# A change to a kernel

A Trainium2 kernel in raw Bass. Each change is traced through the code before it is run; then its result is given, and at the end why.

## The inputs

From the reference program:

~~~python
D_MODEL = 1024
BATCH = 1
SEQ = 256
DEPTH = 1
HEAD_DIM = 64
MOBA_HEADS = 8
MOBA_WIDTH = MOBA_HEADS * HEAD_DIM
MOBA_BLOCK = 256
MOBA_TOPK = 3
MOBA_Q_CHUNK = 16
DIFF_HEADS = 4
DIFF_QK_DIM = HEAD_DIM
DIFF_V_DIM = 2 * HEAD_DIM
DIFF_WIDTH = DIFF_HEADS * DIFF_V_DIM
MIX_WIDTH = MOBA_WIDTH + DIFF_WIDTH
IN_SPLITS = (MOBA_WIDTH, MOBA_WIDTH, MOBA_WIDTH,
             DIFF_HEADS * 2 * DIFF_QK_DIM, DIFF_HEADS * 2 * DIFF_QK_DIM, DIFF_WIDTH)
IN_COLS = sum(IN_SPLITS)
ATTN_Q_BLOCK = 128
ROPE_THETA = 10000.0
EPS = 1e-6
NEG_INF = -1e30
PEER_HEADS = 8
PEER_NKEYS = 128
PEER_EXPERTS = PEER_NKEYS * PEER_NKEYS
PEER_DK = 256
PEER_HALF = PEER_DK // 2
PEER_TOPK = 16
PEER_TOK_CHUNK = 128
MEM_LEN = 256
N_BRANCH = 3
MIX_W = D_MODEL // 2
CONV_K = 3
SB_HEADS = 8
SB_HEAD_DIM = MIX_W // SB_HEADS
SB_BLOCK = 128
RET_HEADS = 4
RET_HEAD_DIM = MIX_W // RET_HEADS
RET_CHUNK = 128
XA_HEADS = 4
XA_HEAD_DIM = D_MODEL // XA_HEADS
D_FF = 4 * D_MODEL
ROPE_BASE = 10000.0
def setup_inputs(seed=0):
    out = dict(first_inputs(seed))
    for name, value in second_inputs(seed + 1).items():
        if name != "x":
            out[name + "_2"] = value
    return out
def setup_inputs(seed=0):
    import zlib
    import numpy as np
    out = dict(_drawn_inputs(seed))
    spreads = {}
    factors = {'attn_norm': 3.49,
     'q_norm_moba': 6.968,
     'k_norm_moba': 8.0,
     'q_norm_diff': 8.0,
     'k_norm_diff': 8.0,
     'lambda_k1': 183.936,
     'lambda_q2': 7.039,
     'lambda_k2': 8.0,
     'moba_out_gain': 7.491,
     'diff_out_gain': 8.0,
     'ffn_norm': 8.0,
     'norm_mix_g_2': 3.257,
     'b_gate_2': 8.0,
     'conv_b_2': 7.764,
     'ret_norm_g_2': 8.0,
     'norm_xa_g_2': 8.0,
     'norm_mem_g_2': 8.0,
     'norm_mlp_g_2': 16.607,
     'final_g_2': 21.632,
     'lambda_q1': 64.0}
    for name, (base, spread) in spreads.items():
        noise = np.random.default_rng([zlib.crc32(name.encode()), seed]).standard_normal(out[name].shape)
        drawn = base * np.exp(spread * noise) if base else spread * noise
        out[name] = __import__('jax').numpy.asarray(drawn.astype(out[name].dtype))
    for name, factor in factors.items():
        out[name] = (out[name] * factor).astype(out[name].dtype)
    return out
~~~

## The kernel

This version passes the check below. Parts that the changes do not touch are left out, as marked.

~~~python
from contextlib import ExitStack
import numpy as np
import concourse.bass as bass
from concourse import mybir
F32 = mybir.dt.float32
F32R = mybir.dt.float32r
U32 = mybir.dt.uint32
ALU = mybir.AluOpType
ACT = mybir.ActivationFunctionType
AX = mybir.AxisListType.X
P = 128
D = 1024
KT = D // P
T = 256
TT = T // P
# ... lines 16 to 20 left out
SC = 384
# ... lines 22 to 47 left out
STREAM = [("w_in", 24), ("xk", 4), ("w_out", 8), ("query", 16), ("xv0", 4), ("xv1", 4), ("xk_late", 4),
          ("in_nat", 20), ("in_sqk", 8), ("in_conv", 12), ("in_gate", 24), ("branch", 12), ("w_o", 8),
          ("xq", 8), ("xo", 8), ("mlp_up", 32), ("mlp_down", 32)]
FIRST = {}
N_CHUNKS = 0
for _name, _n in STREAM:
    FIRST[_name] = N_CHUNKS
# ... lines 55 to 75 left out
LAST = {_name: FIRST[_name] + _n - 1 for _name, _n in STREAM}
BEFORE = {"ffn": "w_out", "mix": "xk_late", "xa": "w_o", "mlp": "xo", "final": "mlp_down"}
HALVES = {"mix": [(0, 0), (1, 0), (0, 1), (1, 1)]}
for _name in ("ffn", "xa", "mlp", "final"):
    HALVES[_name] = [(0, 0), (0, 1), (1, 0), (1, 1)]
NORMS = ["attn", "mem", "ffn", "mix", "xa", "mlp", "final"]
UNSCALED = ("attn", "ffn", "xa", "mlp")
SUMS = {_name: sorted(_parts, key=lambda part: part[1]) if _name in UNSCALED else _parts
        for _name, _parts in HALVES.items()}
ROPE_BANK, POWER_BANK = 5, 7
def keys_done(step):
    return sum(n for at, n in KEY_PIECES.items() if at < step)
def plan():
    order = []
    def add(key, chunk=None):
        order.append((key, chunk))
    def norm(name):
        for g in range(4):
            add((name, "hT", g))
    def natural(name, n_cols, kc, first):
        for n in range(n_cols):
            for t in range(TT):
                early = name in BEFORE.values() and n == n_cols - 1 and t == 0
                add((name, n, t), None if early else first + (n + 1) * kc - 1)
    def transposed(name, n, first):
        for c in range(n):
            add((name, c), first + 2 * c + 1)
    norm("attn")
# ... lines 104 to 109 stand in the diff
                add(("xk", n), FIRST["xk"] + 2 * n + 1)
        if step in KEY_PIECES:
            add(None, FIRST["xk"] + keys_done(step + 1) // KT - 1)
# ... lines 113 to 127 stand in the diff
        add(("mixT", g))
    for n in range(2):
        for t in range(TT):
            early = n == 1 and t == 0
            add(("w_out", n, t), None if early else FIRST["w_out"] + (7 if n else 5))
    for g in MIX_ORDER[2:]:
        add(("mixT", g))
    norm("ffn")
    for kind, h in QUERY_ORDER:
        add((kind, h), FIRST["query"] + 2 * h + 1 if kind == "query" else None)
    for h in range(AHEAD_HEADS, PEER_H):
        add(("query", h), FIRST["query"] + 2 * h + 1)
        add(("sub", h))
    for n in range(2):
        for key, chunk in values(n):
            add(key, chunk)
    for n in range(2):
        add(("xk_late", n), FIRST["xk_late"] + 2 * n + 1)
    for q in range(2):
        add(("mixh", 0, q))
    add(("in_nat", 0, 0))
    for t in range(TT):
        for half in range(2):
            add(("y", t, half))
    for q in range(2):
        add(("mixh", 1, q))
    add(("in_nat", 0, 1), FIRST["in_nat"] + 3)
    for n in range(1, 5):
# ... lines 156 to 180 left out
    for n in range(3):
        for c in range(2):
            for half in range(2):
                add(("branch", n, c, half), FIRST["branch"] + 4 * n + 2 * c + half)
    natural("w_o", 2, 4, FIRST["w_o"])
    norm("xa")
    transposed("xq", 4, FIRST["xq"])
    for h in range(4):
        add(("xs", h))
    for h in range(5):
        if h < 4:
            add(("xpT", h))
        if h > 0:
            add(("xo_h", h - 1))
    natural("xo", 2, 4, FIRST["xo"])
    norm("mlp")
    transposed("mlp_up", 16, FIRST["mlp_up"])
    natural("mlp_down", 2, 16, FIRST["mlp_down"])
    table, results, last, turn, uses = {}, 0, -1, 0, [0] * 8
    for key, chunk in order:
        if key is None:
            last = chunk
            continue
        last = chunk if chunk is not None else last
        results += chunk is None and key[0] != "y"
        if key[0] == "y":
            bank = 4 + 2 * key[1] + key[2]
        else:
            among = key[0] in ("query", "sub", "xv", "xk_late") or key in (("mixh", 0, 0), ("mixh", 0, 1), ("in_nat", 0, 0))
            first = key[0] == "w_in" or key[:2] == ("attn", "hT")
            heads = key[0] in ("score", "pT", "pv") or key in (("qkT", 0, 1), ("qkT", 1, 1))
            bank = turn % (4 if among else ROPE_BANK if first else KEY_BANK if heads else 8)
            if key[0] == "xk":
                bank = KEY_BANK + key[1]
            else:
                turn = bank + 1
        table[key] = ((bank, uses[bank]), chunk, results, last)
        uses[bank] += 1
# ... lines 219 to 224 stand in the diff
DVE_CHUNKS = [FIRST["w_in"] + c for c in (3, 5, 9, 13, 17, 21)]
def sums_before(name, t):
    count = sum(len(HALVES.get(m, "tt")) for m in NORMS[:NORMS.index(name)])
    if name not in HALVES:
        return count + t + 1
    return count + 1 + max(i for i, (_, tile) in enumerate(SUMS[name]) if tile == t)
def maps_of(unit):
    return [unit] if unit < 8 else [8 + 2 * (unit - 8), 9 + 2 * (unit - 8)]
HEAD_ORDER = [8, 0, 9, 1, 10, 2, 11, 3, 4, 5, 6, 7]
MAP_ORDER = [m for unit in HEAD_ORDER for m in maps_of(unit)]
MIX_ORDER = [2, 3, 0, 1]
TURN_ORDER = [(2, 0), (3, 0), (0, 0), (1, 0), (2, 1), (3, 1), (0, 1), (1, 1)]
KEY_PIECES = {step: n for step, n in zip(range(3, 12), (4, 4, 3, 4, 3, 4, 3, 4, 3))}
# ... lines 238 to 244 stand in the diff
    keys = []
    for name in ("attn", "mem", "mixT", "ffn", "mix", "reT", "sbT", "xa", "xo_h", "mlp"):
        if name == "mix":
            keys += [("mixh", t, q) for t in range(TT) for q in range(2)]
        elif name in NORMS:
            keys += [(name, "hT", g) for g in range(4)]
        else:
            keys += [(name, g) for g in (MIX_ORDER if name == "mixT" else range(2 if name in ("reT", "sbT") else 4))]
    return {key: i + 1 for i, key in enumerate(keys)}
def build(nc, x_in, mem_in, stream, sub_keys, experts, ffn_rows, c1_in, c2_in, c3_in, fg_in, out):
    at = plan()
    with ExitStack() as ctx:
        sems = {}
        def S(name):
            if name not in sems:
                sems[name] = ctx.enter_context(nc.semaphore(name))
            return sems[name]
        start = -(-nc.sbuf_base // 128) * 128
        place = [0]
        def tensor_at(name, shape, dtype, off):
            return nc.alloc_sbuf_tensor_at(name, [P] + shape, dtype, offset=start + 4 * off)
        def tensor(name, shape, dtype=F32):
            off = place[0]
            place[0] += -(-int(np.prod(shape)) // 8) * 8
            assert start + 4 * place[0] <= nc.sbuf_usable_end
            return tensor_at(name, shape, dtype, off)
        def line(words):
            place[0] = -(-place[0] // 32) * 32 + words
# ... lines 273 to 277 left out
        hT_at = place[0]
# ... lines 279 to 285 left out
        arena_at = place[0]
# ... lines 287 to 311 left out
        rstd = {m: stats(TT) for m in NORMS}
# ... lines 313 to 318 left out
        proj1 = [tiles(A(2048 + 1024 * g, 1024)) for g in range(6)]
        t1, t2 = A(9728, 128), A(10240, 1024)
        qkT = [A(11264 + 1024 * g, 1024).rearrange("p (h t) -> p h t", h=4) for g in range(4)]
# ... lines 322 to 325 left out
        pT = A(22784, 12 * SC).rearrange("p (m n) -> p m n", m=12)
# ... lines 327 to 331 left out
        hd_ss = [stats(16) for _ in range(4)]
# ... lines 333 to 397 left out
        def take(eng, key):
            (bank, _), chunk, results, _ = at[key]
            if key[0] == "y":
                eng.wait_ge(S("y_done"), 2 * key[1] + key[2] + 1)
            elif chunk is None:
                eng.wait_ge(result_done, results)
            else:
                eng.wait_ge(chunk_done, chunk + 1)
# ... lines 406 to 430 left out
        def nat_keys(name):
            if name == "y":
                return [(("y", t, half), t, slice(512 * half, 512 * half + 512))
                        for t in range(TT) for half in range(2)]
            return [((name, n, t), t, slice(512 * n, 512 * n + 512)) for n in range(2) for t in range(TT)]
        ADDED = {"ffn": "w_out", "mix": "y", "xa": "w_o", "mlp": "xo", "final": "mlp_down"}
        seq = {m: i for i, m in enumerate(NORMS)}
# ... lines 438 to 441 left out
        def _(sp):
# ... lines 443 to 457 left out
        def _(pe):
# ... lines 459 to 466 left out
            def natural(name, kc, n, lhs, first, ready=None):
                out_t = [open_bank(pe, (name, n, t)) for t in range(TT)]
                def pair(i, t):
                    for kk in range(2):
                        k = 2 * i + kk
                        mm = product(out_t[t][:, :], [part[:, t * P:(t + 1) * P] for part in lhs(k)],
                                     weight(first + n * kc + i, slice(kk * 512, (kk + 1) * 512)),
                                     k == 0, k == 2 * kc - 1)
                    return mm
                tail = RING if at[(name, n, 0)][1] is None else 0
                for i in range(kc - tail):
                    wait_weight(first + n * kc + i)
                    if ready:
                        ready(i)
                    for t in range(TT):
                        mm = pair(i, t)
                    mm.then_inc(chunk_done, 1)
                if tail:
                    for i in range(kc - tail, kc):
                        wait_weight(first + n * kc + i)
                        mm = pair(i, 0)
                    mm.then_inc(result_done, 1)
                    for i in range(kc - tail, kc):
                        pair(i, 1).then_inc(chunk_done, 1)
# ... lines 491 to 502 left out
            def keep_busy(bank, n):
                for _ in range(n):
# ... lines 505 to 507 left out
                keep_busy(bank, busy)
                if ready:
                    pe.wait_ge(*ready)
                for i, part in enumerate(parts):
                    mm = pe.transpose(bank[:, i * P:(i + 1) * P], part, ident)
                mm.then_inc(result_done, 1)
            def norm(name, src):
                four = [open_bank(pe, (name, "hT", g)) for g in range(4)]
                for t in range(TT):
                    if name == "attn":
                        pe.wait_ge(S(f"x_loaded{t}"), 16)
                    elif name in UNSCALED:
                        for key, tile, _ in nat_keys(ADDED[name]):
                            if tile == t:
                                wait_evacuated(pe, key)
                    else:
                        pe.wait_ge(S("xn_ready"), 2 * scaled_seq[name] + t + 1)
                    for g in range(4):
                        for i in range(2):
                            k = 2 * g + i
                            mm = pe.transpose(four[g][:, i * T + t * P:i * T + (t + 1) * P],
                                              src[:, t, k * P:(k + 1) * P], ident)
                        if t == TT - 1:
                            mm.then_inc(result_done, 1)
            def normed(name):
                return lambda g: wait_evacuated(pe, (name, "hT", g))
            def h_(k):
                return hT[k]
            def h_1(k):
# ... lines 537 to 550 stand in the diff
                bank = open_bank(pe, ("score", m))
                keep_busy(bank, busy)
                for g in (q, k):
                    wait_evacuated(pe, ("qkT", g, pair // 2))
                pe.matmul(bank[:, 0:P], qkT[q][r:r + 64, pair, 0:P], qkT[k][r:r + 64, pair, 0:P],
# ... lines 556 to 561 stand in the diff
                turn(("pT", u), [pm[:, m, i * P:(i + 1) * P] for i in range(3)], busy, ready)
            def attend(key, probs, v, w):
                bank = open_bank(pe, key)
                pe.matmul(bank[:, 0:w], probs[:, 0:P], v[0], start=True, stop=True)
                pe.matmul(bank[:, w:2 * w], probs[:, P:2 * P], v[0], start=True, stop=False)
                pe.matmul(bank[:, w:2 * w], probs[:, 2 * P:SC], v[1], start=False, stop=True)\
                  .then_inc(result_done, 1)
            for t in range(TT):
                wait_evacuated(pe, ("w_in", 4, t))
                wait_evacuated(pe, ("w_in", 5, t))
            xk_banks = {}
            def memory(piece):
                i, k = piece // KT, piece % KT
                c = FIRST["xk"] + i
                if i % 2 == 0 and k == 0:
                    xk_banks[i // 2] = open_bank(pe, ("xk", i // 2))
                if k == 0:
                    wait_weight(c)
                mm = product(xk_banks[i // 2][:, i % 2 * T:(i % 2 + 1) * T], weight(c, slice(k * P, (k + 1) * P)),
                             hT[k], k == 0, k == KT - 1)
                if k == KT - 1:
                    mm.then_inc(chunk_done, 1)
# ... lines 584 to 603 stand in the diff
                    wait_evacuated(pe, ("pT", u))
                    attend(("pv", u), pT[:, u, :], [proj1[g][:, t, h * w:(h + 1) * w] for t in range(TT)], w)
            def turn_mix(half):
                for g in MIX_ORDER[2 * half:2 * half + 2]:
                    turn(("mixT", g), [att[:, t, k * P:(k + 1) * P] for k in (2 * g, 2 * g + 1) for t in range(TT)],
                         3 if g == MIX_ORDER[0] else 0, (S("att_normed"), half + 1))
            def out_pair(i, t):
                n, g = OUT_CHUNKS[i]
                for kk in range(2):
                    k = 2 * g + kk
                    mm = product(out_banks[n, t][:, :], [part[:, t * P:(t + 1) * P] for part in hT_1[k]],
                                 weight(FIRST["w_out"] + i, slice(kk * 512, (kk + 1) * 512)),
                                 k == 4, k == 3)
                return mm
            turn_mix(0)
            out_banks = {(n, t): open_bank(pe, ("w_out", n, t)) for n in range(2) for t in range(TT)}
            keep_busy(out_banks[0, 0], 4)
            for i in range(6):
                if i == PLAIN_TURNED:
                    turn_mix(1)
                wait_weight(FIRST["w_out"] + i)
                if OUT_CHUNKS[i][0] == 0:
                    wait_evacuated(pe, ("mixT", OUT_CHUNKS[i][1]))
                for t in range(TT):
                    mm = out_pair(i, t)
                mm.then_inc(chunk_done, 1)
            for i in range(6, 8):
                wait_weight(FIRST["w_out"] + i)
                mm = out_pair(i, 0)
# ... lines 633 to 671 left out
            for t in range(TT):
                y_banks = [open_bank(pe, ("y", t, half)) for half in range(2)]
# ... lines 674 to 676 left out
                for i in range(n_tile):
# ... lines 678 to 680 left out
                    if slot in CHUNK_AT:
                        i_chunk = CHUNK_AT.index(slot)
                        h, j = AHEAD_HEADS + i_chunk // 2, i_chunk % 2
                        if h >= PEER_H + 4:
# ... lines 685 to 688 left out
                            transposed_into(xk_bank[:, j * T:(j + 1) * T], FIRST["xk_late"] + 2 * n + j, None, h_)
                        elif h >= PEER_H:
# ... lines 691 to 708 left out
                    for half in range(2):
                        mm = pe.matmul(y_banks[half][:, :], diag[:, slot % DIAGS, :],
                                       rows_buf[BUFFER[slot]][:, D + 512 * half:D + 512 * half + 512],
# ... lines 712 to 721 left out
            for n in range(1, 5):
                natural("in_nat", 4, n, h_, FIRST["in_nat"])
# ... lines 724 to 785 left out
            for n in range(3):
# ... lines 787 to 789 left out
                for c in range(2):
                    for half in range(2):
                        ch = FIRST["branch"] + 4 * n + 2 * c + half
                        bank = open_bank(pe, ("branch", n, c, half))
# ... lines 794 to 800 left out
            for n in range(2):
                natural("w_o", 4, n, h_, FIRST["w_o"], (lambda g: pe.wait_ge(S("merged"), g + 1)) if n == 0 else None)
# ... lines 803 to 830 left out
            for n in range(2):
                natural("xo", 4, n, h_, FIRST["xo"], (lambda g: wait_evacuated(pe, ("xo_h", g))) if n == 0 else None)
# ... lines 833 to 835 left out
            for n in range(2):
                natural("mlp_down", 16, n, lambda k: (hid_hl[:, 0, k, :], hid_hl[:, 1, k, :]), FIRST["mlp_down"],
                        (lambda i: pe.wait_ge(S("hidden"), i + 1)) if n == 0 else None)
        @block.scalar
        def _(act):
# ... lines 841 to 855 left out
            def copy_out(key, dst, scale=1.0, n=512, last=True, src=None):
                hi_before(key)
                bank = take(act, key)
                ins = nc.scalar.activation(dst, bank[:, 0:n] if src is None else src(bank), ACT.Copy, scale=scale)
                if last:
                    ins.then_inc(evac_sem(key), 1)
# ... lines 862 to 868 left out
            def sumsq(name, src, junk, of=range(TT)):
                if name not in HALVES:
                    for t in range(TT):
                        if name == "attn":
                            act.wait_ge(S(f"x_loaded{t}"), 16)
                        nc.scalar.activation(junk[:, t, :], src[:, t, :], ACT.Square,
                                             accum_out=ss[name][:, 0, t:t + 1]).then_inc(S("sumsq"), 1)
                    return
                last = LAST[BEFORE[name]]
                hi_parts(last - 1)
                for i, (n, t) in enumerate(SUMS[name]):
                    if t not in of:
                        continue
                    hi_parts(last + 2 if name == "ffn" and n and not t else last - 1 if n == 0 and name != "mix" else last if t == 0 else last + RING - 1)
                    for key, tile, cols in nat_keys(ADDED[name]):
                        if tile == t and cols.start == 512 * n:
                            wait_evacuated(act, key)
                    cols = slice(512 * n, 512 * n + 512)
                    nc.scalar.activation(junk[:, t, cols], src[:, t, cols], ACT.Square,
                                         accum_out=ss[name][:, n, t:t + 1]).then_inc(S("sumsq"), 1)
            def sub_out(h):
                hi_before(("sub", h))
                act.wait_ge(S("rstd"), 2 * seq["ffn"] + TT)
                bank = take(act, ("sub", h))
                for t in range(TT):
                    ins = nc.scalar.activation(scores[:, h, t, :, :], bank[:, 256 * t:256 * t + 256], ACT.Copy,
                                               scale=rstd["ffn"][:, t:t + 1])
                ins.then_inc(evac_sem(("sub", h)), 1)
            def norm_out(name, gcol):
                for g in range(4):
                    ks = (2 * g, 2 * g + 1)
                    split_hi((name, "hT", g), [hT_of[name][k] for k in ks], [gcol[:, k:k + 1] for k in ks])
            act.dma_start(c1[:, :], c1_in).then_inc(S("c1_loaded"), 16)
# ... lines 902 to 917 stand in the diff
                    nc.scalar.activation(head_root[n], head_mean[n], ACT.Sqrt, scale=0.25).then_inc(S("head_roots"), 1)
                if n == 2:
                    act.wait_ge(S("mem_loaded"), 16)
                    sumsq("mem", mem, memn)
                if n == 4:
                    for t in range(TT):
                        act.wait_ge(S("rstd"), 2 * seq["mem"] + t + 1)
                        nc.scalar.activation(memn[:, t, :], mem[:, t, :], ACT.Copy, scale=rstd["mem"][:, t:t + 1])\
                          .then_inc(S("xn_ready"), 1)
            act.wait_ge(S("lam_sums"), 1)
            nc.scalar.activation(lam[:, 2:4], lam[:, 0:2], ACT.Exp).then_inc(S("lam_exp"), 1)
            def heads_out(order):
                for g, half in order:
                    copy_out(("qkT", g, half), qkT[g][:, 2 * half:2 * half + 2, :])
            heads_out(TURN_ORDER[:4])
            def exps(m):
                wait_evacuated(act, ("score", m))
                nc.scalar.activation(pm[:, m, 0:P], pm[:, m, 0:P], ACT.Exp, bias=nmax[:, 2 * m:2 * m + 1],
                                     scale=-1.0, accum_out=psums[:, 2 * m:2 * m + 1])
                nc.scalar.activation(pm[:, m, P:SC], pm[:, m, P:SC], ACT.Exp, bias=nmax[:, 2 * m + 1:2 * m + 2],
                                     scale=-1.0, accum_out=psums[:, 2 * m + 1:2 * m + 2]).then_inc(S("exps"), 1)
            def park(keys, name, n):
                for i, (key, _) in enumerate(keys):
                    piece = n if name == "xk" else 2 + n if name == "xk_late" else 4 + 2 * i + n
                    place = stage[2 + n if name == "xk_late" else n if name == "xk" else 2 + i]
                    copy_out(key, place)
                    wait_evacuated(act, key)
                    act.dma_start(kv_park[:, piece, :], place).then_inc(S("kv_parked"), 16)
            def att_square(units, cols):
                for u in units:
                    wait_evacuated(act, ("pv", u))
                nc.scalar.activation(xn[:, :, cols], att[:, :, cols], ACT.Square).then_inc(S("att_squares"), 1)
# ... lines 950 to 970 stand in the diff
            hi_parts(LAST["xk"] + RING)
            act.wait_ge(S("head_gain"), 1)
            att_square(range(8), slice(0, 512))
            for g in MIX_ORDER[:2]:
                mix_hi(g)
            for g in MIX_ORDER[2:]:
                mix_hi(g)
            act.wait_ge(S("kv_parked"), 16 * 2)
            act.dma_start(subk, sub_keys).then_inc(S("subk_loaded"), 16)
            act.dma_start(gain_rows, ffn_rows).then_inc(S("gain_loaded"), 16)
            hi_parts(LAST["w_out"])
            sumsq("ffn", xs, xn, (0,))
            norm_out("ffn", con("g_ffn"))
            sumsq("ffn", xs, xn, (1,))
            def gate_exps(u):
                act.wait_ge(S("gate_args"), u + 1)
                nc.scalar.activation(gates[:, 16 * u:16 * u + 16], best_s[:, u, :], ACT.Exp,
                                     bias=neg_best[:, u:u + 1], accum_out=gsum[:, u:u + 1])\
                  .then_inc(S("gate_exps"), 1)
            def weigh(slot, count=BATCH):
                act.wait_ge(S("dots"), slot + count)
                g = gelus[:, slot % 16:slot % 16 + count]
                own.link(nc.scalar.activation(g, dots[:, slot:slot + count], ACT.Gelu))
                act.wait_ge(S("gates_ready"), slot // PEER_K + 1)
                for i in range(slot, slot + count):
                    own.mark(nc.scalar.activation(w_slot[:, i % 16:i % 16 + 1], gelus[:, i % 16:i % 16 + 1],
                                                  ACT.Copy, scale=gates[:, i:i + 1]))
                own.sync()
# ... lines 999 to 1003 left out
            def query_out(h):
                if h >= 2:
                    wait_evacuated(act, ("sub", h - 2))
                copy_out(("query", h), queryT[:, h % 2, :, :])
# ... lines 1008 to 1025 left out
            for first, count in BATCHES:
                weigh(first, count)
                for slot in range(first, first + count):
# ... lines 1029 to 1044 left out
                    if slot == CHUNK_AT[-1] + 3:
                        hi_parts(LAST["xk_late"] + RING)
# ... lines 1047 to 1057 left out
            for n in range(5):
                for t in range(TT):
                    copy_out(("in_nat", n, t), nat2[n][:, t, :])
            for c in range(4):
                copy_out(("in_sqk", c), sqkT[:, c // 2, 2 * (c % 2):2 * (c % 2) + 2, :])
            for w in range(2):
                for hp in range(2):
                    copy_out(("rT", w, hp), rT[w][:, 2 * hp:2 * hp + 2, :])
            for q in range(2):
                hi_parts(LAST["in_sqk"] + RING + 2 * q)
# ... lines 1068 to 1071 left out
            for c in range(6):
                copy_out(("in_conv", c), cv[:, c // 2, 2 * (c % 2):2 * (c % 2) + 2, :])
# ... lines 1074 to 1085 left out
            for h in range(4):
                copy_out(("ro", h), o_ret[:, :, h * P:(h + 1) * P], n=2 * P,
# ... lines 1088 to 1093 left out
            for q in range(2):
                copy_out(("so", q), o_stick[:, :, 256 * q:256 * q + 256].rearrange("p t (h d) -> p t h d", h=4),
# ... lines 1096 to 1107 left out
            for c in range(4):
                copy_out(("xq", c), xqT[:, 2 * c:2 * c + 2, :])
# ... lines 1110 to 1118 left out
            for h in range(5):
                if h < 4:
                    copy_out(("xpT", h), xpT[:, h, :, :])
# ... lines 1122 to 1138 left out
        def _(pool):
# ... lines 1140 to 1144 left out
            def norm_tile(name, t):
                pool.wait_ge(S("sumsq"), sums_before(name, t))
                dst, first = rstd[name][:, t:t + 1], ss[name][:, 0, t:t + 1]
# ... lines 1148 to 1152 left out
                nc.gpsimd.tensor_tensor(dst, dst, minus_half[:, 0:1], ALU.pow).then_inc(S("rstd"), 1)
            def norm(name):
                if name in BEFORE:
                    lo_parts(LAST[BEFORE[name]] + (RING if name in UNSCALED else 0))
                norm_tile(name, 0)
                if name in BEFORE:
                    lo_parts(LAST[BEFORE[name]] + RING - 2)
# ... lines 1160 to 1165 left out
            def lo_parts(last):
                last = min(last, N_CHUNKS - 1)
                while made[0] <= last:
# ... lines 1169 to 1174 left out
                    elif made[0] in DVE_CHUNKS:
# ... lines 1176 to 1183 left out
            norm("attn")
            lo_parts(FIRST["w_in"] + 15)
# ... lines 1186 to 1192 left out
            lo_parts(LAST["w_out"] + 1)
            norm_tile("ffn", 0)
            lo_parts(LAST["w_out"] + 3)
            norm_tile("ffn", 1)
            lo_parts(FIRST["query"] + FIRST_LO - 1)
            def gather(slot):
# ... lines 1199 to 1205 left out
                elif b >= 11:
                    pool.wait_ge(chunk_done, LAST["xk_late"] + 1)
                elif b >= 8:
# ... lines 1209 to 1213 left out
            for slot in range(SLOTS):
                if slot in LOW_AT:
                    lo_parts(FIRST["query"] + 2 * AHEAD_HEADS + LOW_AT[slot])
                if slot == CHUNK_AT[-1] + 2 * PEER_K:
                    lo_parts(LAST["xk_late"] + RING)
# ... lines 1219 to 1228 left out
        def _(dve):
# ... lines 1230 to 1241 left out
            def scaled(name, t, src, dst):
                dve.wait_ge(S("rstd"), 2 * seq[name] + t + 1)
                v.tensor_scalar(dst[:, t, :], src[:, t, :], rstd[name][:, t:t + 1], None, ALU.mult)\
# ... lines 1245 to 1249 left out
            def add(key, t, cols):
                bank = take(dve, key)
                if key[0] == "mlp_down":
                    v.scalar_tensor_tensor(xs[:, t, cols], bank[:, :], hidden_scale[:, t:t + 1], xs[:, t, cols],
                                           ALU.mult, ALU.add).then_inc(evac_sem(key), 1)
                    return
                v.tensor_tensor(xs[:, t, cols], xs[:, t, cols], bank[:, :], ALU.add).then_inc(evac_sem(key), 1)
# ... lines 1257 to 1266 left out
            own.mark(v.tensor_scalar(head_eps, ss["attn"][:, 0, :], EPS / D, EPS * EPS, ALU.mult, ALU.add))
            norm_low("attn", con("g_attn"))
# ... lines 1269 to 1298 left out
            for g in range(4):
# ... lines 1300 to 1308 left out
                for t in range(TT):
                    bank = take(dve, ("w_in", g, t))
# ... lines 1311 to 1318 left out
                    v.tensor_tensor(o2[:, :, :, 32:64], qt[:, :, :, 0:32],
                                    sg[:, :, 32:64].unsqueeze(1).to_broadcast([P, nh, w, 32]), ALU.mult)\
                     .then_inc(evac_sem(("w_in", g, t)), 1)
                low_part(DVE_CHUNKS[2 + g])
                for t in range(TT):
                    wait_evacuated(dve, ("w_in", g, t))
                own.sync()
                for t in range(TT):
                    turned = banks[ROPE_BANK + t][:, :]
                    own.mark(v.tensor_tensor(turned, turned, t2[:, t * 512:(t + 1) * 512], ALU.add))
                dve.wait_ge(S("head_roots"), g + 1)
                own.link(v.reciprocal(head_step[g], head_root[g]))
                own.link(v.scalar_tensor_tensor(head_step[g], head_step[g], 0.25, head_mean[g], ALU.mult, ALU.mult))
                own.link(v.tensor_tensor(head_step[g], head_step[g], head_root[g], ALU.add))
                own.link(v.reciprocal(head_power[g], head_step[g]))
                for t in range(TT):
                    ins = v.tensor_tensor(proj1[g][:, t, :].rearrange("p (h n) -> p h n", n=64),
                                          banks[ROPE_BANK + t][:, :].rearrange("p (h n) -> p h n", n=64),
                                          head_power[g][:, 8 * t:8 * t + 8].unsqueeze(2).to_broadcast([P, 8, 64]),
                                          ALU.mult)
                    if t == 0:
                        own.mark(ins)
                ins.then_inc(S("roped"), 1)
            dve.wait_ge(S("lam_exp"), 1)
            own.link(v.tensor_tensor(lam[:, 4:5], lam[:, 3:4], lam[:, 2:3], ALU.subtract))
            own.link(v.tensor_scalar(lam[:, 5:6], lam[:, 4:5], -LAMBDA_INIT, None, ALU.add))
            mask = o_c2["mask"]
            a0 = att[:, :, 0:512].rearrange("p t (h n) -> p t h n", n=64)
            a1 = att[:, :, 512:1024].rearrange("p t (h n) -> p t h n", n=128)
            r0 = o_rs[:, 0:16].rearrange("p (t h) -> p t h", t=TT)
            r1 = o_rs[:, 16:24].rearrange("p (t h) -> p t h", t=TT)
# ... lines 1350 to 1356 stand in the diff
                        for t, cols in ((0, slice(0, P)), (1, slice(P, SC))):
                            ins = v.tensor_tensor_reduce(out=pm[:, m, cols], in0=bank[:, cols], in1=mask[:, cols],
                                                         scale=-0.125, scalar=3.0e38, op0=ALU.add, op1=ALU.min,
                                                         accum_out=nmax[:, 2 * m + t:2 * m + t + 1])
                        ins.then_inc(evac_sem(("score", m)), 1)
                if 1 <= step < 13:
                    u = HEAD_ORDER[step - 1]
                    a = maps_of(u)[0]
                    n = 2 * len(maps_of(u))
                    dve.wait_ge(S("exps"), MAP_ORDER.index(maps_of(u)[-1]) + 1)
                    own.link(v.reciprocal(prec[:, 2 * a:2 * a + n], psums[:, 2 * a:2 * a + n]))
                    if u >= 8:
                        own.link(v.scalar_tensor_tensor(prec[:, 2 * a + 2:2 * a + 4], prec[:, 2 * a + 2:2 * a + 4],
                                                        lam[:, 5:6], psums[:, 2 * a:2 * a + 2], ALU.mult, ALU.mult))
                        for t, cols in ((0, slice(0, P)), (1, slice(P, SC))):
                            ins = v.scalar_tensor_tensor(pm[:, a, cols], pm[:, a + 1, cols],
                                                         prec[:, 2 * a + 2 + t:2 * a + 3 + t], pm[:, a, cols],
                                                         ALU.mult, ALU.add)
                        ins.then_inc(S("diffed"), 1)
                if step == 1:
                    norm_low("mem", con("g_mem"))
                if 2 <= step < 14 and HEAD_ORDER[step - 2] in TURNED_BY_DVE:
# ... lines 1379 to 1395 stand in the diff
                    v.tensor_tensor(att[:, :, o:o + w], tiles(bank[:, 0:2 * w]),
                                    prec[:, 2 * a:2 * a + 2].unsqueeze(2).to_broadcast([P, 2, w]), ALU.mult)\
                     .then_inc(evac_sem(("pv", u)), 1)
            dve.wait_ge(S("att_squares"), 2)
            v.tensor_reduce(o_ss[:, 0:16].rearrange("p (t h) -> p t h", t=TT),
                            xn[:, :, 0:512].rearrange("p t (h n) -> p t h n", n=64), AX, ALU.add)\
             .then_inc(S("att_sums"), 1)
            for g in MIX_ORDER[:2]:
                mix_lo(g)
            dve.wait_ge(S("att_rstd"), 2)
            v.tensor_tensor(a0, a0, r0.unsqueeze(3).to_broadcast([P, 2, 8, 64]), ALU.mult)\
             .then_inc(S("att_normed"), 1)
            for g in MIX_ORDER[2:]:
                mix_lo(g)
            add_and_scale("ffn", None)
            norm_low("ffn", con("g_ffn"))
            def top16(vals, best, idx):
                own.link(v.max(best[:, 0:8], vals))
                own.mark(v.max_index(idx[:, 0:8], best[:, 0:8], vals))
                own.sync()
                own.link(v.match_replace(vals, best[:, 0:8], vals, -3.0e38))
                own.link(v.max(best[:, 8:16], vals))
                own.mark(v.max_index(idx[:, 8:16], best[:, 8:16], vals))
            def pairs(u):
                own.mark(v.tensor_copy(top_f, top_u))
                own.link(v.tensor_tensor(cand.rearrange("p (a b) -> p a b", a=16),
                                         top_s[:, 0, :].unsqueeze(2).to_broadcast([P, 16, 16]),
                                         top_s[:, 1, :].unsqueeze(1).to_broadcast([P, 16, 16]), ALU.add))
# ... lines 1424 to 1448 left out
            def select(u, part):
# ... lines 1450 to 1455 left out
                elif u == 0 and part == 2:
# ... lines 1457 to 1460 left out
                elif u == 0:
# ... lines 1462 to 1467 left out
                elif part == 2:
# ... lines 1469 to 1494 left out
            def normed_rows(t):
                dve.wait_ge(S("rstd"), 2 * seq["ffn"] + t + 1)
                own.link(v.scalar_tensor_tensor(xn[:, t, :], xs[:, t, :], rstd["ffn"][:, t:t + 1], gain_rows,
# ... lines 1498 to 1618 left out
            for n in range(3):
                for c in range(2):
                    for half in range(2):
                        key = ("branch", n, c, half)
                        k = 4 * c + 2 * half
# ... lines 1624 to 1630 left out
                        else:
                            wait_evacuated(dve, ("in_gate", (n * KT + k) // 2))
                            wait_evacuated(dve, ("branch", n - 1, c, half))
# ... lines 1634 to 1644 left out
            dve.wait_ge(S("rstd"), 2 * seq["xa"] + TT)
            own.link(v.tensor_scalar(score_scale, rstd["xa"], 1.0 / 16, None, ALU.mult))
# ... lines 1647 to 1667 left out
            dve.wait_ge(S("rstd"), 2 * seq["mlp"] + TT)
            own.link(v.tensor_tensor(hidden_scale, rstd["mlp"], rstd["mlp"], ALU.mult))
            def to_output(t):
                dve.wait_ge(S("rstd"), 2 * seq["final"] + t + 1)
                dve.wait_ge(S("fg_loaded"), 16)
                v.scalar_tensor_tensor(y_out[:, t, :], xs[:, t, :], rstd["final"][:, t:t + 1], fgain,
# ... lines 1674 to 1711 left out
def kernel(**inputs):
# ... lines 1713 to 1716 left out
    w_in, w_in_2 = a["w_in"][0], a["w_in_2"][0]
    h = 512
    cut = [w_in[:, h * i:h * i + h] for i in (0, 1, 3, 4, 2, 5)]
    seg = [w_in_2[:, h * i:h * i + h] for i in range(10)]
    cb, cc, ch, sq, sk, sv, rq, rk, rv, rg = seg
    parts = {
        "w_in": natural_chunks(np.concatenate(cut, 1)),
# ... lines 1724 to 1754 left out
    arrays = {
        "x": tokens(a["x"][0]).reshape(P, TT, D), "mem": tokens(a["mem_2"][0]).reshape(P, TT, D),
        "stream": np.concatenate([parts[name] for name, _ in STREAM]),
# ... lines 1758 to 1768 left out
    return r.results[0]["out"].reshape(1, T, D)
~~~

## The check

Each version is built for the chip and then run in the instruction-level simulator with its race detector on. The run must end, and the outputs must be finite and agree with the reference within bounds. A version can fail by a data race, a semaphore race, a deadlock, NaN or inf, wrong values, a read of memory that it has not written, or a refusal by the build. The simulator fills memory that was never written with NaN and refuses most reads of bytes that still belong to an earlier tile.

## Change 1, to the kernel above

~~~diff
--- before.py
+++ after.py
@@ -104,6 +104,9 @@
     natural("w_in", 6, 4, FIRST["w_in"])
     for g, half in TURN_ORDER[:4]:
         add(("qkT", g, half))
+    for step in range(2):
+        for m in maps_of(HEAD_ORDER[step]):
+            add(("score", m))
     for step in range(12 + 4):
         for n in range(2):
             if step in KEY_PIECES and keys_done(step) <= 16 * n < keys_done(step + 1):
@@ -113,15 +116,15 @@
         if step == 5:
             for g, half in TURN_ORDER[6:]:
                 add(("qkT", g, half))
-        if step < 12:
+        if 2 <= step < 12:
             for m in maps_of(HEAD_ORDER[step]):
                 add(("score", m))
         if step == 1:
             norm("mem")
             for g, half in TURN_ORDER[4:6]:
                 add(("qkT", g, half))
-        if 3 <= step < 15:
-            add(("pT", HEAD_ORDER[step - 3]))
+        if 2 <= step < 14:
+            add(("pT", HEAD_ORDER[step - 2]))
         if step >= 4:
             add(("pv", HEAD_ORDER[step - 4]))
     for g in MIX_ORDER[:2]:
@@ -219,6 +222,9 @@
     for g in MIX_ORDER[2:]:
         place, chunk, results, _ = table["mixT", g]
         table["mixT", g] = (place, chunk, results - 1, FIRST["w_out"] + PLAIN_TURNED - 1)
+    for g, half in TURN_ORDER[:4]:
+        place, chunk, results, _ = table["qkT", g, half]
+        table["qkT", g, half] = (place, chunk, results, LAST["w_in"] - 3)
     place, chunk, results, last = table["w_out", 1, 0]
     table["w_out", 1, 0] = (place, chunk, results + 2, last)
     return table
@@ -238,7 +244,7 @@
 KEY_BANK = 6
 TURNED_BY_DVE = (3, 5, 7)
 OUT_CHUNKS = [(0, 2), (0, 3), (1, 2), (1, 3), (0, 0), (0, 1), (1, 0), (1, 1)]
-PLAIN_TURNED = 2
+PLAIN_TURNED = 4
 def values(n):
     return [(("xv", n, t), LAST[f"xv{n}"]) for t in range(TT)]
 def split_order():
@@ -537,14 +543,12 @@
                 return hT_1[k]
             pe.wait_ge(S("c1_loaded"), 16)
             norm("attn", xs)
-            for n in range(6):
+            for n in range(5):
                 natural("w_in", 4, n, h_, FIRST["w_in"], normed("attn") if n == 0 else None)
             def turn_heads(order):
                 for g, half in order:
                     turn(("qkT", g, half), [proj1[g][:, t, p * P:(p + 1) * P]
                                             for p in (2 * half, 2 * half + 1) for t in range(TT)])
-            pe.wait_ge(S("roped"), 4)
-            turn_heads(TURN_ORDER[:4])
             def score(m, busy=0):
                 q, k = (0, 1) if m < 8 else (2, 3)
                 pair, r = m % 8 // 2, 64 * (m % 2)
@@ -556,6 +560,16 @@
                           start=True, stop=True)
                 pe.matmul(bank[:, P:SC], qkT[q][r:r + 64, pair, P:T], qkT[k][r:r + 64, pair, 0:T],
                           start=True, stop=True).then_inc(result_done, 1)
+            def among_values(i):
+                if i == 2:
+                    pe.wait_ge(S("roped"), 4)
+                    turn_heads(TURN_ORDER[:4])
+                elif i == 3:
+                    for m in maps_of(HEAD_ORDER[0]):
+                        score(m)
+            natural("w_in", 4, 5, h_, FIRST["w_in"], among_values)
+            for m in maps_of(HEAD_ORDER[1]):
+                score(m)
             def turn_probs(u, busy):
                 ready = (S("exps"), MAP_ORDER.index(u) + 1) if u < 8 else (S("diffed"), u - 7)
                 m = maps_of(u)[0]
@@ -584,20 +598,20 @@
             for step in range(16):
                 if step == 5:
                     turn_heads(TURN_ORDER[6:])
-                if step < 12:
+                if 2 <= step < 12:
                     for m in maps_of(HEAD_ORDER[step]):
-                        score(m, 4 if step == 0 and m == MAP_ORDER[0] else 0)
+                        score(m, 1)
                 if step == 1:
                     norm("mem", memn)
                     turn_heads(TURN_ORDER[4:6])
+                if 2 <= step < 14:
+                    turn_probs(HEAD_ORDER[step - 2], 2 if step >= 12 else 0)
                 if step in KEY_PIECES:
                     if keys_done(step) == 0:
                         for g in range(4):
                             normed("mem")(g)
                     for piece in range(keys_done(step), keys_done(step + 1)):
                         memory(piece)
-                if 3 <= step < 15:
-                    turn_probs(HEAD_ORDER[step - 3], 2 if step >= 12 else 0)
                 if step >= 4:
                     u = HEAD_ORDER[step - 4]
                     g, w, h = (4, 64, u) if u < 8 else (5, 128, u - 8)
@@ -902,16 +916,18 @@
             sumsq("attn", xs, xn)
             act.wait_ge(S("c1_loaded"), 16)
             norm_out("attn", con("g_attn"))
-            for n in range(6):
+            def values_out(n, t):
+                act.wait_ge(S("rstd"), 2 * seq["attn"] + t + 1)
+                copy_out(("w_in", n, t), proj1[n][:, t, :], rstd["attn"][:, t:t + 1])
+            for n in range(5):
                 for t in range(TT):
                     hi_before(("w_in", n, t))
                     bank = take(act, ("w_in", n, t))
                     if n < 4:
                         nc.scalar.activation(sq1[n][:, t * 512:(t + 1) * 512], bank[:, :], ACT.Square)\
                           .then_inc(S("squares"), 1)
-                    else:
-                        act.wait_ge(S("rstd"), 2 * seq["attn"] + t + 1)
-                        copy_out(("w_in", n, t), proj1[n][:, t, :], rstd["attn"][:, t:t + 1])
+                    elif n == 4:
+                        values_out(n, t)
                 if n < 4:
                     hi_parts(FIRST["w_in"] + 4 * n + 3 + RING)
                     act.wait_ge(S("head_means"), n + 1)
@@ -950,21 +966,24 @@
             def mix_hi(g):
                 ks = (2 * g, 2 * g + 1)
                 split_hi(("mixT", g), [hT_1[k] for k in ks], [ghead[:, k:k + 1] for k in ks])
-            for step in range(13):
+            for step in range(14):
                 if step < 12:
                     for m in maps_of(HEAD_ORDER[step]):
                         exps(m)
+                if step == 0:
+                    for t in range(TT):
+                        values_out(5, t)
                 if step == 1:
                     norm_out("mem", con("g_mem"))
                     heads_out(TURN_ORDER[4:6])
                 if step == 4:
                     heads_out(TURN_ORDER[6:])
-                if step == 6:
+                if step == 7:
                     park([(("xk", 0), None)], "xk", 0)
-                if step == 9:
+                if step == 10:
                     att_square(range(8, 12), slice(512, 1024))
-                if step >= 1:
-                    u = HEAD_ORDER[step - 1]
+                if step >= 2:
+                    u = HEAD_ORDER[step - 2]
                     if u not in TURNED_BY_DVE:
                         copy_out(("pT", u), pT[:, u, :], n=SC)
             park([(("xk", 1), None)], "xk", 1)
@@ -1350,7 +1369,7 @@
             def mix_lo(g):
                 ks = (2 * g, 2 * g + 1)
                 split_lo(("mixT", g), [hT_1[k] for k in ks], [ghead[:, k:k + 1] for k in ks])
-            for step in range(12 + 3):
+            for step in range(12 + 4):
                 if step < 12:
                     for m in maps_of(HEAD_ORDER[step]):
                         bank = take(dve, ("score", m))
@@ -1379,17 +1398,17 @@
                     u = HEAD_ORDER[step - 2]
                     bank = take(dve, ("pT", u))
                     v.tensor_copy(pT[:, u, :], bank[:, 0:SC]).then_inc(evac_sem(("pT", u)), 1)
-                if step == 10:
+                if step == 11:
                     dve.wait_ge(S("att_squares"), 1)
                     v.tensor_reduce(o_ss[:, 16:24].rearrange("p (t h) -> p t h", t=TT),
                                     xn[:, :, 512:1024].rearrange("p t (h n) -> p t h n", n=128), AX, ALU.add)\
                      .then_inc(S("att_sums"), 1)
-                if step == 13:
+                if step == 12:
                     dve.wait_ge(S("att_rstd"), 1)
                     v.tensor_tensor(a1, a1, r1.unsqueeze(3).to_broadcast([P, 2, 4, 128]), ALU.mult)\
                      .then_inc(S("att_normed"), 1)
-                if step >= 3:
-                    u = HEAD_ORDER[step - 3]
+                if step >= 4:
+                    u = HEAD_ORDER[step - 4]
                     bank = take(dve, ("pv", u))
                     a, w = maps_of(u)[0], 64 if u < 8 else P
                     o = u * 64 if u < 8 else 512 + (u - 8) * P
~~~

### Trace

1. Hunks in order.
- `plan()`: the scores of steps 0 and 1 are listed right after the first four `qkT` keys. The step loop scores only from step 2, and `pT` moves from lag 3 to lag 2.
- End of `plan()`: `last` of the first four `qkT` keys becomes `LAST["w_in"] - 3`.
- `PLAIN_TURNED` goes from 2 to 4.
- PE: `w_in` columns 0 to 4 run plainly. Column 5 runs with the callback `among_values`, which turns four `qkT` at i == 2 and scores unit 8 at i == 3. Unit 0 is scored after it.
- PE step loop: scores from step 2, `keep_busy` of 1, `turn_probs` at lag 2 and ahead of `memory`.
- ACT front: column 5 leaves the first loop; `values_out` is the helper.
- ACT step loop: 14 steps, `values_out(5, t)` in step 0, park at 7, `att_square` at 10, `pT` at lag 2.
- DVE: 16 steps, `tensor_reduce` at 11, `att_normed` multiply at 12, `pv` at lag 4.

2. Bank numbers from `plan()`. The rule is `bank = turn % (4 if among else ROPE_BANK if first else KEY_BANK if heads else 8)`, then `turn = bank + 1`. `ROPE_BANK` is 5 and `KEY_BANK` is 6.
- `norm("attn")` takes banks 0, 1, 2, 3, leaving turn 4.
- `w_in`, modulo 5: (0,0)=4, (0,1)=0, (1,0)=1, (1,1)=2, (2,0)=3, (2,1)=4, (3,0)=0, (3,1)=1, (4,0)=2, (4,1)=3, (5,0)=4, (5,1)=0, leaving turn 1.
- The first four `qkT` keys, (2,0), (3,0), (0,0), (1,0), all have half 0, so they are not in `heads` and go modulo 8: banks 1, 2, 3, 4. Turn is 5.
- `HEAD_ORDER[0]` is 8 with maps 8 and 9. Modulo 6, score 8 gets bank 5 and score 9 gets bank 0.
- Unit 0, map 0, gets bank 1.

3. Do these banks meet one that is still in use? Column 5 runs as `natural("w_in", 4, 5, h_, FIRST["w_in"], among_values)`. Its first line is `out_t = [open_bank(pe, (name, n, t)) for t in range(TT)]`, so banks 4 and 0 are opened before i = 0. `at[("w_in", 5, 0)][1]` is a chunk number, so `tail` is 0 and the loop covers i = 0 to 3.
- i = 0 and 1: `pair(i, t)` accumulates into banks 4 and 0, k = 0 to 3 of 8. The stop flag belongs to k == 7, at i = 3.
- i = 2: `ready(2)` runs before `pair`. It waits for `roped` >= 4, then calls `turn_heads(TURN_ORDER[:4])`.
- The fourth turn, ("qkT", 1, 0), is placed in bank 4, where ("w_in", 5, 0) is half summed.

4. What orders the fourth turn? The body of `open_bank` is left out. The table gives `(bank, uses[bank])` for that purpose. Bank 4 is used by w_in(0,0) as 0, w_in(2,1) as 1, w_in(5,0) as 2 and qkT(1,0) as 3, so a correct opening needs three evacuations of bank 4, the third being that of w_in(5,0).

5. Can w_in(5,0) be evacuated at that moment? Its reader is ACT: `values_out(5, t)` ends in `copy_out(("w_in", n, t), ...)`, which calls `take`. The key has a chunk, so `take` waits on `chunk_done` for `FIRST["w_in"] + 23`, plus one. That increment comes from `mm.then_inc(chunk_done, 1)` at i = 3 of the same PE loop, after the turn at i = 2. PE therefore waits for an evacuation that needs PE's own later products.

6. ACT's side has a second obstacle. It runs `heads_out(TURN_ORDER[:4])`, then `exps(8)` and `exps(9)`, and only then `values_out(5, t)`. The fourth `copy_out` takes qkT(1,0), which waits for a `result_done` increment from the turn PE has not issued. So ACT does not reach `values_out` either. The loop is closed on both engines.

7. Could the table patches lift this? The new patch keeps `place` and changes only the fourth field, `last`. The bank and use stay (4, 3). Nothing in `order` moves the qkT keys ahead of w_in(5, ·), and `ROPE_BANK` is unchanged. The collision stays.

8. Does the wait on `roped` stop PE even before that? `squares` for n = 0 to 3 come from ACT's first loop and need only columns 0 to 3, which PE has finished. DVE for g = 3 performs `low_part(DVE_CHUNKS[5])`, chunk 21, the second chunk of column 5. Whether its ring slot is free depends on left-out lines, but PE reaches i = 1 without `roped`, so it consumes chunks 20 and 21 first. Printed lines show no earlier circle.

9. Score 9 at i == 3 repeats the fault: bank 0 holds w_in(5,1), whose last `pair` follows in the same trip, while ACT's `values_out(5, 1)` comes after `exps(9)`. It is a second circle, unreached.

10. If `open_bank` did not wait, the fourth turn would overwrite the partial sum in bank 4; the Trainium skill's PSUM page says such a `first_mm` clears the bits of the whole bank over the written quadrants, giving wrong sums. That would require an opener without reuse protection, against the recorded use counts.

11. Later places. `turn_probs` in step s needs `exps` or `diffed` of unit s - 2; DVE raises `diffed` for it in step s - 1, so that closes. Park at step 7: pieces done after PE step 7 number 18, at least the 16 of xk 0, and PE gets there without ACT's step-7 `pT` copy. `att_square` at ACT step 10 needs pv of unit 11, `HEAD_ORDER[6]`, which DVE writes at step 6 + 4 = 10; its pT copy was at ACT step 8. That closes. The DVE reduce at 11 follows the step-10 `pv`. `att_normed` half 1 at step 12 touches columns 512 to 1023, whose pv units were all written by step 10. No further fault shows.

12. Weighing: the bank 4 circle is certain on every schedule, because it is program order on PE against an evacuation of its own unfinished accumulation. It is met before the bank 0 circle. The forecast is that PE stops opening the bank for ("qkT", 1, 0), ACT stops in `heads_out`, and the kernel hangs.

Verdict before the run: it deadlocks (chance of passing: 4 in 100).

### Result

The version deadlocked.

~~~text
DeadlockException: Deadlock detected!
simulate(): machine quiescent with 70 timeline(s) still parked — deadlock:
  core 0 I-10637: parked on SemWait { wait: SyncWait { sync_type: semaphore, id: 113, ant_name: Some("result_done"), wait_mode: sem_ge_imm, wait_value: Some(9), wait_reg: None }, receive_overhead_ns: 7 }
  core 0 I-12716: parked on SemWait { wait: SyncWait { sync_type: semaphore, id: 118, ant_name: Some("lo_made"), wait_mode: sem_ge_reg, wait_value: None, wait_reg: Some("SP_tmp_83") }, receive_overhead_ns: 0 }
  core 0 I-466: parked on SemWait { wait: SyncWait { sync_type: semaphore, id: 108, ant_name: Some("bank_evacuated4"), wait_mode: sem_ge_imm, wait_value: Some(3), wait_reg: None }, receive_overhead_ns: 29 }
[cut]
~~~

## Trying a fix

Steps 3 to 6 found it. `bank_evacuated4` >= 3 is the opening of ("qkT", 1, 0), use 3 of bank 4, which needs w_in(5,0) evacuated. `result_done` >= 9 fits the first score, map 8, after eight transposed results. Step 9's bank 0 repeats it.

~~~diff
--- before.py
+++ after.py
@@ -200,4 +200,5 @@
     transposed("mlp_up", 16, FIRST["mlp_up"])
     natural("mlp_down", 2, 16, FIRST["mlp_down"])
+    beside = [("qkT", g, half) for g, half in TURN_ORDER[:4]] + [("score", m) for m in maps_of(HEAD_ORDER[0])]
     table, results, last, turn, uses = {}, 0, -1, 0, [0] * 8
     for key, chunk in order:
@@ -214,4 +215,7 @@
             heads = key[0] in ("score", "pT", "pv") or key in (("qkT", 0, 1), ("qkT", 1, 1))
             bank = turn % (4 if among else ROPE_BANK if first else KEY_BANK if heads else 8)
+            if key in beside:
+                while bank in [table["w_in", 5, t][0][0] for t in range(TT)]:
+                    bank += 1
             if key[0] == "xk":
                 bank = KEY_BANK + key[1]
~~~

The turns get banks 1, 2, 3, 5 and scores 8, 9 get 1, 2, so neither open sum is touched; bank 5 is free after `roped` 4. Score 0 takes 3, `mem` takes 4 to 7, the next turns 0 and 1, and step 2 starts at bank 2 as before. The risk is in left-out lines: `hi_before` with `last` 20 must make chunk 23 ready, and the earlier scores must not meet live arena data. Chance of passing: 77 in 100.

The patched version passed the check.

The pass confirms the cause: with qkT in banks 1, 2, 3, 5 and scores 8 and 9 in 1 and 2, neither open sum of column 5 is reopened, and `hi_before` with `last` 20 sufficed. The patch cures the circle, and the `while` covers bank 0 too. It gives up no part of the change: the scores already wait for the `qkT` evacuations that their banks need. The patched version was not run on a chip.

## Why change 1 failed

The deciding rule is in code and message: a bank is reopened only after its previous user is evacuated, and here the reader of a `w_in` sum waits for that sum's last product before it evacuates it. Before the change all six columns of `w_in` finished before the turns, so the shared bank 4 did no harm.

A chip would hang too (not run): the Trainium skill's page on debugging hangs names unsatisfiable semaphore waits as a cause.

The trace in hindsight. The forecast was right. Steps 3 to 6 decided it. Step 4 rested on the left-out body of `open_bank`; the message settles that it waits per bank, which also disposes of the alternative in step 10. Step 8 left the ring slots open; the parked wait on `bank_evacuated4` shows that PE got past `roped` >= 4. The second circle of step 9 follows from the code but was never reached: score 9 in bank 0 would need a fourth evacuation, that of w_in(5,1). The later places closed in step 11 agree with its pass.

To carry over. When work is inserted inside an open accumulation loop, recompute the bank of every inserted key and compare it with the banks the loop holds open: a reuse wait there depends on products the same engine has yet to issue.
